# Full 128-row tiles for the 32 sample tokens in the memory attention and in the gated token mixing

A Trainium2 kernel in Tile, reviewed for correctness before it was run.

## The reference

~~~python
import jax, jax.numpy as jnp
from jax import lax
import numpy as np
D_MODEL = 2048
BATCH = 1
SEQ = 512
DEPTH = 1
DEC_BATCH = 1
DEC_SEQ = 32
PAST_LEN = 128
CHUNK = 64
MEM_LEN = 256
RET_HEADS = 8
RET_HEAD_DIM = 128
RET_WIDTH = RET_HEADS * RET_HEAD_DIM
GMLP_GROUPS = 4
GMLP_GROUP_DIM = 128
GMLP_WIDTH = GMLP_GROUPS * GMLP_GROUP_DIM
GMLP_CHUNK = 128
XA_HEADS = 4
XA_HEAD_DIM = 128
XA_WIDTH = XA_HEADS * XA_HEAD_DIM
MIX_WIDTH = RET_WIDTH + GMLP_WIDTH + XA_WIDTH
IN_WIDTH = 4 * RET_WIDTH + 3 * GMLP_WIDTH + 2 * XA_WIDTH
ROPE_BASE = 10000.0
EPS = 1e-6
kernel_name = "hybrid_retention_gmlp_memxattn_stream_step"
def rmsnorm(x, g):
    x32 = x.astype(jnp.float32)
    y = x32 * lax.rsqrt(jnp.mean(x32 * x32, axis=-1, keepdims=True) + EPS)
    return (y * g.astype(jnp.float32)).astype(x.dtype)
def layernorm(x, g):
    x32 = x.astype(jnp.float32)
    mu = jnp.mean(x32, axis=-1, keepdims=True)
    var = jnp.mean(jnp.square(x32 - mu), axis=-1, keepdims=True)
    return ((x32 - mu) * lax.rsqrt(var + EPS) * g.astype(jnp.float32)).astype(x.dtype)
def rope(x, pos):
    dh = x.shape[-1]
    inv_freq = ROPE_BASE ** (-jnp.arange(0, dh, 2, dtype=jnp.float32) / dh)
    ang = pos.astype(jnp.float32)[:, None] * inv_freq[None, :]
    cos = jnp.cos(ang)[None, :, None, :]
    sin = jnp.sin(ang)[None, :, None, :]
    x32 = x.astype(jnp.float32)
    x1, x2 = x32[..., : dh // 2], x32[..., dh // 2:]
    return jnp.concatenate([x1 * cos - x2 * sin, x1 * sin + x2 * cos], axis=-1)
def retention_block(q, k, v, S0, log_gamma):
    L = q.shape[1]
    idx = jnp.arange(L, dtype=jnp.float32)
    diff = idx[:, None] - idx[None, :]
    causal = diff >= 0
    decay = jnp.where(causal[None], jnp.exp(log_gamma[:, None, None] * jnp.where(causal, diff, 0.0)[None]), 0.0)
    scores = jnp.einsum('bihd,bjhd->bhij', q, k) * decay[None]
    o_intra = jnp.einsum('bhij,bjhe->bihe', scores, v)
    q_decay = jnp.exp(log_gamma[None, :] * (idx[:, None] + 1.0))
    o_cross = jnp.einsum('bihd,bhde->bihe', q, S0) * q_decay[None, :, :, None]
    k_decay = jnp.exp(log_gamma[None, :] * (L - 1.0 - idx[:, None]))
    S_new = jnp.exp(log_gamma * L)[None, :, None, None] * S0 + jnp.einsum(
        'bjhd,bjhe->bhde', k * k_decay[None, :, :, None], v)
    return o_intra + o_cross, S_new
def retention_forward(q, k, v, S0, log_gamma):
    B, L, H, Dh = q.shape
    blk = CHUNK if L % CHUNK == 0 else L
    n = L // blk
    def to_blocks(t):
        return jnp.moveaxis(t.reshape(B, n, blk, H, t.shape[-1]), 1, 0)
    def step(S, qkv):
        qb, kb, vb = qkv
        o, S_next = retention_block(qb, kb, vb, S, log_gamma)
        return S_next, o
    S_final, o = lax.scan(step, S0.astype(jnp.float32), (to_blocks(q), to_blocks(k), to_blocks(v)))
    o = jnp.moveaxis(o, 0, 1).reshape(B, L, H, v.shape[-1])
    return o, S_final
def head_groupnorm(o, g):
    mu = jnp.mean(o, axis=-1, keepdims=True)
    var = jnp.mean(jnp.square(o - mu), axis=-1, keepdims=True)
    B, L, H, D = o.shape
    return ((o - mu) * lax.rsqrt(var + EPS)).reshape(B, L, H * D) * g.astype(jnp.float32)
def memory_kv(mem, g_mem, w_mem_kv):
    B, M, _ = mem.shape
    kv = rmsnorm(mem, g_mem) @ w_mem_kv
    mk, mv = jnp.split(kv, 2, axis=-1)
    return mk.reshape(B, M, XA_HEADS, XA_HEAD_DIM), mv.reshape(B, M, XA_HEADS, XA_HEAD_DIM)
def hybrid_layer(x, pos, S0, mem_k, mem_v, g_norm, w_in, g_ret, g_gmlp, w_s, b_s, w_out):
    B, L, _ = x.shape
    h = rmsnorm(x, g_norm)
    proj = h @ w_in
    cuts = [RET_WIDTH, 2 * RET_WIDTH, 3 * RET_WIDTH, 4 * RET_WIDTH,
            4 * RET_WIDTH + GMLP_WIDTH, 4 * RET_WIDTH + 2 * GMLP_WIDTH, 4 * RET_WIDTH + 3 * GMLP_WIDTH,
            4 * RET_WIDTH + 3 * GMLP_WIDTH + XA_WIDTH]
    rq, rk, rv, rg, gu, gv, gg, aq, ag = jnp.split(proj, cuts, axis=-1)
    rq = rope(rq.reshape(B, L, RET_HEADS, RET_HEAD_DIM), pos)
    rk = rope(rk.reshape(B, L, RET_HEADS, RET_HEAD_DIM), pos) * (RET_HEAD_DIM ** -0.5)
    rv = rv.reshape(B, L, RET_HEADS, RET_HEAD_DIM).astype(jnp.float32)
    log_gamma = jnp.log(1.0 - 2.0 ** (-5.0 - jnp.arange(RET_HEADS, dtype=jnp.float32)))
    ro, S_new = retention_forward(rq, rk, rv, S0, log_gamma)
    ro = head_groupnorm(ro, g_ret).astype(x.dtype) * jax.nn.silu(rg)
    gv_n = layernorm(gv, g_gmlp)
    blk = GMLP_CHUNK if L % GMLP_CHUNK == 0 else L
    n = L // blk
    vb = gv_n.reshape(B, n, blk, GMLP_GROUPS, GMLP_GROUP_DIM)
    w_mask = jnp.tril(w_s[:, :blk, :blk])
    s = jnp.einsum('gij,bnjgc->bnigc', w_mask, vb) + b_s[:, :blk].T[None, None, :, :, None]
    go = gu * s.reshape(B, L, GMLP_WIDTH) * jax.nn.silu(gg)
    aq = aq.reshape(B, L, XA_HEADS, XA_HEAD_DIM).astype(jnp.float32)
    sc = jnp.einsum('blhd,bmhd->bhlm', aq, mem_k.astype(jnp.float32)) * (XA_HEAD_DIM ** -0.5)
    p = jax.nn.softmax(sc, axis=-1)
    ao = jnp.einsum('bhlm,bmhd->blhd', p, mem_v.astype(jnp.float32)).reshape(B, L, XA_WIDTH)
    ao = ao.astype(x.dtype) * jax.nn.silu(ag)
    out = x + jnp.concatenate([ro, go, ao], axis=-1) @ w_out
    return out, S_new, gv_n
def setup_inputs(seed: int = 0) -> dict:
    key = jax.random.key(seed)
    ks = jax.random.split(key, 20)
    f32 = jnp.float32
    nrm = lambda k, shape, scale: jax.random.normal(k, shape, f32) * scale
    return {
        "x_prompt": nrm(ks[0], (BATCH, SEQ, D_MODEL), 1.0),
        "x_sample": nrm(ks[1], (DEC_BATCH, DEC_SEQ, D_MODEL), 1.0),
        "mem_prompt": nrm(ks[2], (BATCH, MEM_LEN, D_MODEL), 1.0),
        "state_ret": nrm(ks[3], (DEPTH, DEC_BATCH, RET_HEADS, RET_HEAD_DIM, RET_HEAD_DIM), 0.5),
        "cache_mem_k": nrm(ks[4], (DEPTH, DEC_BATCH, MEM_LEN, XA_HEADS, XA_HEAD_DIM), 1.0),
        "cache_mem_v": nrm(ks[5], (DEPTH, DEC_BATCH, MEM_LEN, XA_HEADS, XA_HEAD_DIM), 1.0),
        "g_norm": 1.0 + nrm(ks[6], (DEPTH, D_MODEL), 0.02),
        "w_in": nrm(ks[7], (DEPTH, D_MODEL, IN_WIDTH), D_MODEL ** -0.5),
        "g_ret": 1.0 + nrm(ks[8], (DEPTH, RET_WIDTH), 0.02),
        "g_gmlp": 1.0 + nrm(ks[9], (DEPTH, GMLP_WIDTH), 0.02),
        "w_s": nrm(ks[10], (DEPTH, GMLP_GROUPS, GMLP_CHUNK, GMLP_CHUNK), GMLP_CHUNK ** -0.5),
        "b_s": 1.0 + nrm(ks[11], (DEPTH, GMLP_GROUPS, GMLP_CHUNK), 0.02),
        "g_mem": 1.0 + nrm(ks[12], (DEPTH, D_MODEL), 0.02),
        "w_mem_kv": nrm(ks[13], (DEPTH, D_MODEL, 2 * XA_WIDTH), D_MODEL ** -0.5),
        "w_out": nrm(ks[14], (DEPTH, MIX_WIDTH, D_MODEL), MIX_WIDTH ** -0.5),
        "g_final": 1.0 + nrm(ks[15], (D_MODEL,), 0.02),
    }
def reference(x_prompt, x_sample, mem_prompt, state_ret, cache_mem_k, cache_mem_v,
              g_norm, w_in, g_ret, g_gmlp, w_s, b_s, g_mem, w_mem_kv, w_out, g_final):
    b_p, l_p, _ = x_prompt.shape
    l_s = x_sample.shape[1]
    pos_p = jnp.arange(l_p, dtype=jnp.int32)
    pos_s = PAST_LEN + jnp.arange(l_s, dtype=jnp.int32)
    hp, hs = x_prompt, x_sample
    sp_list, mk_list, mv_list, ss_list, vs_list = [], [], [], [], []
    for l in range(DEPTH):
        mk, mv = memory_kv(mem_prompt, g_mem[l], w_mem_kv[l])
        S0p = jnp.zeros((b_p, RET_HEADS, RET_HEAD_DIM, RET_HEAD_DIM), jnp.float32)
        hp, Sp, _ = hybrid_layer(hp, pos_p, S0p, mk, mv, g_norm[l], w_in[l], g_ret[l],
                                 g_gmlp[l], w_s[l], b_s[l], w_out[l])
        hs, Ss, vs = hybrid_layer(hs, pos_s, state_ret[l], cache_mem_k[l], cache_mem_v[l],
                                  g_norm[l], w_in[l], g_ret[l], g_gmlp[l], w_s[l], b_s[l], w_out[l])
        sp_list.append(Sp)
        mk_list.append(mk)
        mv_list.append(mv)
        ss_list.append(Ss)
        vs_list.append(vs)
    y_prompt = rmsnorm(hp, g_final)
    y_sample = rmsnorm(hs, g_final)
    return (y_prompt, y_sample, jnp.stack(sp_list), jnp.stack(mk_list), jnp.stack(mv_list),
            jnp.stack(ss_list), jnp.stack(vs_list))
_first_inputs = setup_inputs
def setup_inputs(seed=0):
    import zlib
    import numpy as np
    out = dict(_first_inputs(seed))
    spreads = {}
    factors = {}
    for name, (base, spread) in spreads.items():
        noise = np.random.default_rng([zlib.crc32(name.encode()), seed]).standard_normal(out[name].shape)
        drawn = base * np.exp(spread * noise) if base else spread * noise
        out[name] = __import__('jax').numpy.asarray(drawn.astype(out[name].dtype))
    for name, factor in factors.items():
        out[name] = (out[name] * factor).astype(out[name].dtype)
    return out
_narrow_inputs = setup_inputs
def setup_inputs(seed=0):
    out = dict(_narrow_inputs(seed))
    wider = {'g_ret': 9.13, 'g_gmlp': 3.22, 'b_s': 11.68, 'g_mem': 3.26, 'g_final': 3.09}
    for name, times in wider.items():
        mean = out[name].mean()
        out[name] = (mean + times * (out[name] - mean)).astype(out[name].dtype)
    return out
_drawn_inputs = setup_inputs
def setup_inputs(seed=0):
    import zlib
    import numpy as np
    out = dict(_drawn_inputs(seed))
    spreads = {}
    factors = {}
    for name, (base, spread) in spreads.items():
        noise = np.random.default_rng([zlib.crc32(name.encode()), seed]).standard_normal(out[name].shape)
        drawn = base * np.exp(spread * noise) if base else spread * noise
        out[name] = __import__('jax').numpy.asarray(drawn.astype(out[name].dtype))
    for name, factor in factors.items():
        out[name] = (out[name] * factor).astype(out[name].dtype)
    return out
~~~

## The kernel before

This version passed the check below.

Parts that the change does not touch are left out, as marked.

~~~python
from contextlib import ExitStack
from itertools import chain, zip_longest
import concourse.bass as bass
import concourse.tile as tile
from concourse import mybir
from concourse._compat import with_exitstack
F32 = mybir.dt.float32
F32R = mybir.dt.float32r
AF = mybir.ActivationFunctionType
ALU = mybir.AluOpType
AX = mybir.AxisListType
P = 128
D = 2048
KT = 16
TP = 512
TS = 32
T = TP + TS
TH = T // 2
RH = 8
GG = 4
XH = 4
MEM = 256
EPS = 1e-6
DH = 128
KS = 8
GAMMA = [1.0 - 2.0 ** (-5.0 - h) for h in range(RH)]
C_RQ, C_RK, C_RV, C_RG = 0, 1024, 2048, 3072
C_GU, C_GV, C_GG, C_AQ, C_AG = 4096, 4608, 5120, 5632, 6144
PAIRS = ([(f"xa{h}", C_AQ + h * P, C_AG + h * P) for h in range(XH)]
# ... lines 30 to 32 left out
NO = 8
CAT = (["xa0", "xa1", "xa2", "xa3", "r4", "r5", "g0", "g2"] + ["r0", "r1", "r2", "r3", "r6", "r7", "g1", "g3"])
ORDER = [n for n, _, _ in PAIRS] + [f"o{i}" for i in range(NO)]
K_ID, K_TRI, K_KA, K_KD, K_KS, K_QD, K_QD2, K_COS, K_SIN, K_ALL = (
    0, 128, 256, 264, 272, 280, 288, 296, 840, 1384)
G_MEM, G_NORM, G_RET, G_FIN, G_ALL = 0, KT, 2 * KT, 2 * KT + RH, 3 * KT + RH
def constant_table():
# ... lines 40 to 44 left out
    t[:, K_TRI:K_TRI + P] = (j[:, None] <= j[None, :]).astype(f)
    pos = np.concatenate([np.arange(TP), 128 + np.arange(TS)]).astype(f)
    inv = np.power(f(10000.0), -np.arange(0, DH, 2, dtype=f) / f(DH)).astype(f)
    ang = (pos[None, :] * inv[:, None]).astype(f).astype(np.float64)
# ... lines 49 to 56 left out
    t[:, K_KD:K_KD + RH] = s * g ** (P - 1 - jj)
    t[:, K_KS:K_KS + RH] = s * g ** (TS - 1 - jj)
    t[:, K_QD:K_QD + RH] = g ** (jj + 1)
    t[:, K_QD2:K_QD2 + RH] = g ** (2 * (jj + 1))
    return t
@with_exitstack
def step_kernel(ctx: ExitStack, tc: tile.TileContext, a, o):
    nc = tc.nc
    fixed = [True]
    def put(instruction):
        if fixed[0]:
            tc.keep_in_program_order(instruction)
    def copy(out, in_, scale=1.0):
        put(nc.scalar.activation(out=out, in_=in_, func=AF.Copy, scale=scale))
    def tt(out, in0, in1, op):
        put(nc.vector.tensor_tensor(out=out, in0=in0, in1=in1, op=op))
    def stt(out, in0, scalar, in1, op0, op1):
        put(nc.vector.scalar_tensor_tensor(out=out, in0=in0, scalar=scalar, in1=in1, op0=op0, op1=op1))
    def matmul(out, lhsT, rhs, start, stop, **more):
        put(nc.tensor.matmul(out, lhsT=lhsT, rhs=rhs, start=start, stop=stop, **more))
    const = ctx.enter_context(tc.tile_pool(name="const", bufs=1))
    wp = ctx.enter_context(tc.tile_pool(name="wp", bufs=3))
    ap = ctx.enter_context(tc.tile_pool(name="ap", bufs=1))
    dp = ctx.enter_context(tc.tile_pool(name="dp", bufs=1, space=bass.MemoryType.DRAM))
    pmm = ctx.enter_context(tc.tile_pool(name="pmm", bufs=2, space=bass.MemoryType.PSUM))
    psm = ctx.enter_context(tc.tile_pool(name="psm", bufs=2, space=bass.MemoryType.PSUM))
    ct = const.tile([P, K_COS], F32, name="ct")
    gall = const.tile([P, G_ALL], F32, name="gall")
    gm, gn = gall[:, G_MEM:G_MEM + KT], gall[:, G_NORM:G_NORM + KT]
    gret, gfin = gall[:, G_RET:G_RET + RH], gall[:, G_FIN:G_FIN + KT]
    mhalf = const.tile([P, 8], F32, name="mhalf")
    ones = const.tile([P, P], F32, name="ones")
    ident = ct[:, K_ID:K_ID + P]
    tri = ct[:, K_TRI:K_TRI + P]
    cat = [dp.tile([P, 2, KS, TH], F32, name=f"cat{i}") for i in range(2)]
    cats = {b: dp.tile([P, KS, TH], F32, name=f"cat{b}") for b in ("S1", "S2", "S3", "S4")}
# ... lines 93 to 97 left out
    def acc(tag, name):
        return pmm.tile([P, 512], F32, tag=tag, name=name)
    def small(name):
        return psm.tile([P, 1024], F32, tag="sm", name=name)
    def tokens(t):
        return P if t < 4 else TS
    def token_tiles(t0, t1):
        return [(t, min(t + P, t1)) for t in range(t0, t1, P)]
    def rsqrt(out, in_, n):
        nc.gpsimd.tensor_tensor(out=out, in0=in_, in1=mhalf[0:n, 0:1].to_broadcast([n, in_.shape[1]]), op=ALU.pow)
    def split(hi, lo, src):
        copy(hi, src)
        tt(lo, src, hi.bitcast(F32), ALU.subtract)
    A = {}
    def new_block(b, name):
        at = "S3" if b == "21" else b
        if b == "S4":
            t = ap.tile([P, 2, KS, TH], F32R, tag="S4", name=f"{name}S4")
            A[b] = [t[:, 0], t[:, 1]]
        else:
            A[b] = [ap.tile([P, KS, TH], F32R, tag=f"{at}{u}", name=f"{name}{b}{u}") for u in "hl"]
        return A[b]
    def raw_weight(name):
        return wp.tile([P, KS, 2, P], F32, tag="raw", name=name, bufs=3)
    def unit(name, shape=None):
        shape = shape or [P, KS, P]
        return (wp.tile(shape, F32R, tag="whi", name=f"h_{name}", bufs=3), wp.tile(shape, F32R, tag="wlo", name=f"l_{name}", bufs=3))
    W = {}
    def load_half(i, half):
        if i < len(ORDER):
            w = W.setdefault(ORDER[i], {})
            if half not in w:
                if i + half == 0:
                    w[half] = ap.tile([P, KS, 2, P], F32, tag="S3h", name="wxa0_0")
                else:
                    w[half] = raw_weight(f"w{ORDER[i]}_{half}")
                nc.sync.dma_start(out=w[half].rearrange("p k b c -> p (k b c)"), in_=a["w"][i, half])
    def sources(name, key):
        w = W[name]
        r1, r2 = w[0], w[1]
        if key == "t2":
            tt(r1[:, :, 0, :], r1[:, :, 1, :], r1[:, :, 0, :], ALU.subtract)
            w["T2"] = wp.tile([P, KS, P], F32, tag="tmp", name=f"{name}T2", bufs=1)
# ... lines 141 to 150 left out
    SEVEN = ("11", "21", "t2", "t1", "t3", "22", "t4")
    FOUR = {"xa0": (), "o0": ("11", "12", "21", "22"),
# ... lines 153 to 155 left out
    def begin():
        if len(begun) < len(units):
# ... lines 158 to 161 left out
            u = unit(f"{name}{key}")
            copy(u[0], src)
            begun.append((src, u))
    def ahead():
# ... lines 166 to 174 left out
    def multiply(ps, w, x, start, middle=None):
        for k in range(KS):
            if middle and k == 3:
                middle()
            for j, (ww, xx) in enumerate(((w[0], x[0]), (w[0], x[1]), (w[1], x[0]))):
                matmul(ps[:, 0:TH], lhsT=ww[:, k, :], rhs=xx[:, k, :], start=start and k == 0 and j == 0,
                                 stop=k == KS - 1 and j == 2, skip_group_check=True)
    def product(ps, name, key, b, start, middle=None):
        ahead()
        multiply(ps, W[name][key], A[b], start, middle)
    def part(name):
        return wp.tile([P, TH], F32, tag="part", name=name, bufs=3)
    def project(name, make, other=iter(()), drain=True):
        i = ORDER.index(name)
        load_half(i + 1, 0)
        x0 = make(f"{name}_0")
        y, x = acc("Y", f"{name}y"), acc("X", f"{name}x")
        product(y, name, "11", "11", True)
        u1 = part(f"{name}u1")
        copy(u1, y[:, 0:TH])
        next(other, None)
        product(x, name, "21", "12", True)
        tt(x0[:, 0:TH], u1, x[:, 0:TH], ALU.add)
        next(other, None)
        product(y, name, "t2", "S2", False)
        u2 = part(f"{name}u2")
        copy(u2, y[:, 0:TH])
        next(other, None)
        z = acc("X", f"{name}z")
        product(z, name, "t1", "S1", True)
        p5 = part(f"{name}p5")
        copy(p5, z[:, 0:TH])
        next(other, None)
        product(y, name, "t3", "S3", False)
# ... lines 209 to 215 left out
        product(y, name, "t4", "22", False)
        copy(x0[:, TH:T], y[:, 0:TH])
        if drain:
            for _ in other:
# ... lines 220 to 224 left out
    def silu2(x, th):
        put(nc.scalar.activation(out=th, in_=x, func=AF.Tanh, scale=0.5))
        stt(x, th, 1.0, x, ALU.add, ALU.mult)
    def token_sums(ps, at, x, tiles, start, stop):
        for i, (t0, t1) in enumerate(tiles):
            matmul(ps[0:t1 - t0, at + i:at + i + 1], lhsT=x[:, t0:t1], rhs=ones[:, 0:1], start=start and i == 0, stop=stop,
                             skip_group_check=True)
    def token_factors(sums, name):
        n, m = sums.shape
        r = const.tile([P, 8], F32, tag="factors", name=name, bufs=2)
        put(nc.vector.tensor_scalar(out=r[0:n, 0:m], in0=sums, scalar1=1.0 / D, scalar2=EPS, op0=ALU.mult, op1=ALU.add))
        rsqrt(r[0:n, 0:m], r[0:n, 0:m], n)
        return r
    def diagonals(r, n, m, pool, name):
        d = pool.tile([n, m, n], F32, name=name)
        tt(d, ident[0:n, 0:n].unsqueeze(1).to_broadcast([n, m, n]), r[0:n, 0:m].unsqueeze(2).to_broadcast([n, m, n]),
           ALU.mult)
        return d
    def to_all_partitions(ps, d):
        n, m, _ = d.shape
        for i in range(0, m, 4):
            k = min(4, m - i)
            matmul(ps[:, i * n:(i + k) * n], lhsT=ones[0:n, :], rhs=d[0:n, i:i + k].rearrange("p i t -> p (i t)"),
                   start=True, stop=True)
    nc.scalar.dma_start(out=gall, in_=a["gains"])
    nc.vector.memset(mhalf, -0.5)
    nc.vector.memset(ones, 1.0)
    warm = small("warm")
    for _ in range(11):
        matmul(warm[:, 0:P], lhsT=ones, rhs=ones, start=True, stop=True)
    def plain(name, end, between):
        ps = {}
# ... lines 257 to 265 left out
    with tc.tile_pool(name="mkv", bufs=1, reuse_waits="tile") as mkv, ExitStack() as ctx_x:
        mkT_p = mkv.tile([P, XH, MEM], F32, name="mkT_p")
        mv_p = mkv.tile([P, 2, 512], F32, name="mv_p")
        pb = ctx_x.enter_context(tc.tile_pool(name="pb", bufs=1, reuse_waits="tile"))
        with tc.tile_pool(name="pa", bufs=1, reuse_waits="tile") as pa:
            mem = [ap.tile([P, KS, MEM], F32, tag=f"12{u}", name=f"mem{u}") for u in "hl"]
            mm = [[ap.tile([P, KS, MEM], F32R, tag=f"S{2 - i}{u}", name=f"mm{i}{u}") for u in "hl"] for i in range(2)]
            rm_bc = pa.tile([P, MEM], F32, name="rm_bc")
            r_bc = pa.tile([P, T], F32, name="r_bc")
            xk = [ap.tile([P, 2, KS, TH], F32, tag="S4", name="x0"), pb.tile([P, 2, KS, TH], F32, name="x1")]
            ssx = pa.tile([P, 6], F32, name="ssx")
# ... lines 277 to 280 left out
            def load_kv(which, q, pieces=1, tag=None):
                if tag:
                    r = ap.tile([P, 4, 512], F32, tag=tag, name=f"{which}{q}")
                else:
                    r = wp.tile([P, 4, 512], F32, tag="raw", name=f"{which}{q}", bufs=3)
# ... lines 286 to 304 left out
            def load_tokens(t):
                n = tokens(t)
                if t < 4:
                    xt[t] = ap.tile([P, D], F32, tag=("S3h", "S3l", "11h", "11l")[t], name=f"xt{t}")
                    nc.sync.dma_start(out=xt[t], in_=a["x"][t * P:t * P + n])
                else:
                    xt[t] = (wp.tile([TS, D // 2], F32, tag="tmp", name="xt4a", bufs=1),
                             const.tile([TS, D // 2], F32, tag="cs", name="xt4b"))
                    for i, x in enumerate(xt[t]):
                        nc.sync.dma_start(out=x, in_=a["x"][t * P:t * P + n, i * D // 2:(i + 1) * D // 2])
            def square_x(t):
                if t < 4:
                    put(nc.scalar.activation(out=xt[t], in_=xt[t], func=AF.Square, accum_out=ssx[:, t:t + 1]))
                else:
                    for i, x in enumerate(xt[t]):
                        put(nc.scalar.activation(out=x, in_=x, func=AF.Square, accum_out=ssx[0:TS, t + i:t + i + 1]))
                    tt(ssx[0:TS, t:t + 1], ssx[0:TS, t:t + 1], ssx[0:TS, t + 1:t + 2], ALU.add)
            def block(b, src):
                hi, lo = new_block(b, "A")
# ... lines 324 to 349 left out
            load_x(12, 16)
            put(nc.vector.memset(ssx, 1.0))
            ku = {}
            def square_mem(u, n):
                i, ks = u // 4, slice(u % 4 * 2, u % 4 * 2 + 2 * n)
                put(nc.scalar.activation(out=mem[i][:, ks], in_=mem[i][:, ks], func=AF.Square))
            def key_unit(u):
                i, k0 = u // 4, u % 4 * 2
                if u < 8:
                    w, src = unit(f"k{u}", [P, 2, 512]), wk[u // 2][:, u % 2 * 2:u % 2 * 2 + 2]
                    if u:
                        copy(w[0], src)
                    for k in (k0, k0 + 1):
                        copy(mm[i][0][:, k], mem[i][:, k], scale=gm[:, KS * i + k:KS * i + k + 1])
                    if not u:
                        copy(w[0], src)
                    tt(w[1], src, w[0].bitcast(F32), ALU.subtract)
                    for k in (k0, k0 + 1):
# ... lines 368 to 395 left out
            def value(v, part=None):
                for k in range(2 * v, 2 * v + 2) if part is None else (2 * v + part,):
                    for m in range(2):
                        for j, (mi, wi) in enumerate(((0, 0), (0, 1), (1, 0))):
# ... lines 400 to 425 left out
            to_all_partitions(ps, d)
            copy(r_bc, ps[:, 0:T])
            value(4, 1)
            square_mem(6, 2)
            scale_x(0, 0, 4)
            value_unit(6)
            for h in range(XH):
                copy(mkT_p[:, h], kps[h][:, 0:MEM])
            value(5)
            value_unit(7)
# ... lines 436 to 440 left out
            first = const.tile([P, 2, T], F32, tag="cs", name="Xxa0")
# ... lines 442 to 444 left out
            def first_products(i, c, g):
# ... lines 446 to 450 left out
                if i:
                    copy(pair[c][:, g * TH:(g + 1) * TH], fps[c, g][:, 0:TH])
            load_half(1, 0)
            load_half(1, 1)
# ... lines 455 to 466 left out
            ps = small("rm_ps")
            token_sums(ps, 512, part0, mem_tiles, True, False)
            token_sums(ps, 512, part1, mem_tiles, False, True)
            rm = token_factors(ps[:, 512:514], "rm")
            tt(h21, h21, h22, ALU.add)
            d = diagonals(rm, P, 2, pa, "rm_d")
            ahead()
            block("S1", h21)
            first_products(1, 0, 1)
            for m in range(2):
                copy(mv_p[:, m], vps[:, m * 512:(m + 1) * 512], scale=rm[:, m:m + 1])
            first_products(1, 1, 1)
            to_all_partitions(ps, d)
            copy(rm_bc, ps[:, 0:MEM])
            tt(h22, h22, h11, ALU.subtract)
            for h in range(XH):
                tt(mkT_p[:, h], mkT_p[:, h], rm_bc, ALU.mult)
            block("S2", h22)
            first_products(1, 0, 0)
            nc.sync.dma_start(out=o["cache_k"], in_=mkT_p)
            nc.sync.dma_start(out=o["cache_v"].rearrange("(m p) c -> p m c", p=P), in_=mv_p)
            first_products(1, 1, 0)
            def last_sums():
                block("S3", h11)
                yield
                tt(h12, h12, h22, ALU.subtract)
                yield
                block("S4", h12)
                put(nc.vector.tensor_scalar(out=gret, in0=gret, scalar1=0.5, scalar2=None, op0=ALU.mult))
                yield
            sums_left = last_sums()
        with tc.tile_pool(name="px", bufs=1, reuse_waits="tile") as px:
            def attend(h, aq, sg):
                hs = slice(h * P, (h + 1) * P)
                mkT_s = px.tile([P, MEM], F32, tag="mk", name=f"mk{h}")
                nc.sync.dma_start(out=mkT_s, in_=a["ck"][:, h])
                silu2(sg, px.tile([P, T], F32, tag="th", name=f"xth{h}"))
                yield
                pr = px.tile([P, 5, MEM], F32, tag="pr", name=f"pr{h}")
                st = px.tile([P, 3, 5], F32, tag="st", name=f"st{h}", bufs=2)
                for (t0, t1) in ((0, 4), (4, 5)):
                    n = tokens(t0)
                    ps = small(f"sc{h}_{t0}")
                    for t in range(t0, t1):
                        matmul(ps[0:n, (t - t0) * MEM:(t - t0 + 1) * MEM],
                                         lhsT=aq[:, t * P:t * P + n], rhs=mkT_p[:, h] if t < 4 else mkT_s, start=True, stop=True)
                    put(nc.vector.tensor_reduce(
                        out=st[0:n, 0, t0:t1],
                        in_=ps[0:n, 0:(t1 - t0) * MEM].rearrange("p (t m) -> p t m", m=MEM),
                        axis=AX.X, op=ALU.max, negate=True))
                    put(nc.vector.tensor_scalar(out=st[0:n, 0, t0:t1], in0=st[0:n, 0, t0:t1], scalar1=DH ** -0.5,
                                            scalar2=None, op0=ALU.mult))
                    for t in range(t0, t1):
                        put(nc.scalar.activation(out=pr[0:n, t, :], in_=ps[0:n, (t - t0) * MEM:(t - t0 + 1) * MEM],
                                             func=AF.Exp, bias=st[0:n, 0, t:t + 1], scale=DH ** -0.5,
                                             accum_out=st[0:n, 1, t:t + 1]))
                    put(nc.vector.reciprocal(out=st[0:n, 2, t0:t1], in_=st[0:n, 1, t0:t1]))
                    put(nc.vector.tensor_scalar(out=st[0:n, 2, t0:t1], in0=st[0:n, 2, t0:t1], scalar1=0.5, scalar2=None,
                                                op0=ALU.mult))
                    for t in range(t0, t1):
                        copy(pr[0:n, t, :], pr[0:n, t, :], scale=st[0:n, 2, t:t + 1])
                yield
                yield
                mv_s = px.tile([P, 2, P], F32, tag="mk", name=f"mv{h}")
                nc.sync.dma_start(out=mv_s, in_=a["cv"][:, :, hs])
                pT = []
                for m in range(2):
                    ps = small(f"pT_ps{h}_{m}")
                    for t in range(5):
                        n = tokens(t)
                        put(nc.tensor.transpose(ps[:, t * P:t * P + n], pr[0:n, t, m * P:(m + 1) * P], ident[0:n, 0:n]))
                    pT.append(px.tile([P, T], F32, tag=("pT", "th")[m], name=f"pT{h}{m}"))
                    copy(pT[m], ps[:, 0:T])
                yield
                ps = small(f"ao{h}")
                for m in range(2):
                    matmul(ps[:, 0:TP], lhsT=mv_p[:, m, hs], rhs=pT[m][:, 0:TP], start=(m == 0), stop=(m == 1))
                for m in range(2):
                    matmul(ps[:, TP:T], lhsT=mv_s[:, m], rhs=pT[m][:, TP:T], start=(m == 0), stop=(m == 1))
                tt(sg, ps[:, 0:T], sg, ALU.mult)
                keep(f"xa{h}", sg)
            other = sums_left
            for h in range(XH):
                other = chain(other, attend(h, *pair))
                if h + 1 < XH:
                    pair = project(f"xa{h + 1}", lambda name: px.tile([P, T], F32, tag="X", name=f"X{name}", bufs=3), other, False)
                    fixed[0] = False
            for _ in other:
                pass
    with tc.tile_pool(name="pr", bufs=1, reuse_waits="tile") as pr_:
        stats = [pr_.tile([P, 5, 8], F32, name=f"stats{i}") for i in range(2)]
        for s_ in stats:
            nc.vector.memset(s_, 1.0)
        def tmp(name):
            return pr_.tile([P, 5, P], F32, tag="tmp", name=name, bufs=3)
        def flat(t):
            return t.rearrange("p t e -> p (t e)")[:, 0:T]
        cs = const.tile([P, 2, T], F32, tag="cs", name="cs")
        nc.scalar.dma_start(out=cs, in_=a["table"][:, K_COS:].rearrange("p (u t) -> p u t", u=2))
        cos, sin = cs[:, 0, :], cs[:, 1, :]
        def rope(x, name):
            sw = flat(tmp(f"sw_{name}"))
            copy(sw[0:64], x[64:128])
            copy(sw[64:128], x[0:64])
            tt(x, x, cos, ALU.mult)
            tt(sw, sw, sin, ALU.mult)
            tt(x, x, sw, ALU.add)
        first_k = pr_.tile([P, 5, P], F32, tag="kn", name="kN0")
        first_v = pr_.tile([P, 5, P], F32, tag="v", name="vN0", bufs=2)
        qk_places = [pr_.tile([P, 5, P], F32, name=f"qk_{i}") for i in range(4)]
        vg_places = [pr_.tile([P, 5, P], F32, name=f"vg_{i}") for i in range(3)]
        for x in qk_places + vg_places:
            nc.gpsimd.memset(x[:, 4, TS:P], 0.0)
        kept = {}
        def scores(h, q, k):
# ... lines 582 to 587 left out
            for t in range(5):
                nc.tensor.matmul(ps[:, t * P:(t + 1) * P], lhsT=k[:, t, :], rhs=q[:, t, :], start=True, stop=True)
            sT = tmp(f"sT{h}")
            stt(sT, ps[:, 0:5 * P].rearrange("p (t i) -> p t i", t=5), ct[:, K_KA + h:K_KA + h + 1],
# ... lines 592 to 594 left out
            for t in range(5):
                nc.tensor.transpose(pk[:, t * P:(t + 1) * P], k[:, t, :], ident)
            kN = pr_.tile([P, 5, P], F32, tag="kn", name=f"kN{h}") if h else first_k
            copy(kN[:, 0:4, :], pk[:, 0:512].rearrange("p (t e) -> p t e", t=4), scale=ct[:, K_KD + h:K_KD + h + 1])
            copy(kN[:, 4, :], pk[:, 512:640], scale=ct[:, K_KS + h:K_KS + h + 1])
            kept[h] = (q, sT, kN)
        def retain(h, x, sg):
# ... lines 602 to 606 left out
            for t in range(5):
                nc.tensor.transpose(pv[:, t * P:(t + 1) * P], x[:, t, :], ident)
            v = pr_.tile([P, 5, P], F32, tag="v", name=f"vN{h}", bufs=2) if h else first_v
            copy(v, pv[:, 0:5 * P].rearrange("p (t e) -> p t e", t=5))
            yield
            pu = small(f"pu{h}")
            for t in range(5):
                nc.tensor.matmul(pu[:, t * P:(t + 1) * P], lhsT=kN[:, t, :], rhs=v[:, t, :], start=True, stop=True)
            S = pr_.tile([P, 6, P], F32, tag="S", name=f"S{h}")
            nc.sync.dma_start(out=S[:, 4, :], in_=a["state_ret"][h])
            copy(S[:, 0, :], pu[:, 0:P])
            for t in range(1, 4):
                stt(S[:, t, :], S[:, t - 1, :], gam ** P, pu[:, t * P:(t + 1) * P], ALU.mult, ALU.add)
            stt(S[:, 5, :], S[:, 4, :], gam ** TS, pu[:, 512:640], ALU.mult, ALU.add)
            nc.sync.dma_start(out=o["state_p"][h], in_=S[:, 3, :])
            nc.sync.dma_start(out=o["state_s"][h], in_=S[:, 5, :])
# ... lines 623 to 625 left out
            for t in range(5):
                nc.tensor.matmul(po[:, t * P:(t + 1) * P], lhsT=sT[:, t, :], rhs=v[:, t, :], start=True, stop=(t == 0))
                if t > 0:
                    nc.tensor.matmul(po[:, t * P:(t + 1) * P], lhsT=q[:, t, :], rhs=S[:, t - 1 if t < 4 else 4, :],
                                     start=False, stop=True)
            s_ = stats[h % 2]
            bn = pr_.tile([P, 5, 6], F32, tag="bn", name=f"bn{h}", bufs=2)
            for t in range(5):
                n = tokens(t)
                nc.vector.bn_stats(out=bn[0:n, t, :], in_=po[0:n, t * P:(t + 1) * P])
                nc.vector.bn_aggr(out=s_[0:n, t, 0:2], in_=bn[0:n, t, :])
# ... lines 637 to 648 left out
            for t in range(5):
                nc.tensor.transpose(pt[:, t * P:(t + 1) * P], on[:, t, :], ident)
            sg = flat(sg)
            stt(sg, pt[:, 0:T], gret[:, h:h + 1], sg, ALU.mult, ALU.mult)
# ... lines 653 to 659 left out
            project(f"vg{h}", in_place(vg_places, h), chain(other, scores(h, q, k)))
            other = retain(h, x, sg)
        gv0 = const.tile([P, 2, T], F32, tag="cs", name="Xgv0")
        gvT = list(project("gv0", lambda name: gv0[:, int(name[-1]), :], other, False))
    with tc.tile_pool(name="pg", bufs=1, reuse_waits="tile") as pg:
        gg_bc = pg.tile([P, 512], F32, name="gg_bc")
        bs_bc = pg.tile([P, 512], F32, name="bs_bc")
        wsT = pg.tile([P, GG, P], F32, name="wsT")
        nc.sync.dma_start(out=wsT, in_=a["wsT"])
        nc.scalar.dma_start(out=gg_bc, in_=a["g_gmlp"].to_broadcast([P, 512]))
        nc.scalar.dma_start(out=bs_bc, in_=a["b_s"].to_broadcast([P, 512]))
        def make(name):
            return pg.tile([P, T], F32, tag="X", name=f"X{name}", bufs=5)
        def cat_sums(k):
            c = pg.tile([P, 2, 2, TH], F32, tag="c", name=f"cats{k}", bufs=2)
            for i in range(2):
                nc.sync.dma_start(out=c[:, i], in_=cat[i][:, :, k])
            b11, b21, b12, b22 = (c[:, i, g] for i in range(2) for g in range(2))
            sums(b11, b21, b12, b22, (b22, b11, b21, b12))
            for b, x in zip(("S1", "S2", "S3", "S4"), (b22, b11, b21, b12)):
                nc.sync.dma_start(out=cats[b][:, k], in_=x)
        def sums(b11, b21, b12, b22, out):
            s1, s2, s3, s4 = out
            tt(s1, b21, b22, ALU.add)
            tt(s3, b11, b21, ALU.subtract)
            tt(s2, s1, b11, ALU.subtract)
            tt(s4, b12, s2, ALU.subtract)
        def in_turn(*steps):
            for step in steps:
                for f in step:
                    f()
                yield
        gvT += project("gv1", make, together(other, in_turn((), (lambda: cat_sums(0),), (), (lambda: cat_sums(1),))))
        gvN = pg.tile([P, 5, 512], F32, name="gvN")
        tt(wsT, wsT, tri.unsqueeze(1).to_broadcast([P, GG, P]), ALU.mult)
        def rows_of_v():
            stats = {}
            for t in range(6):
                if t < 5:
                    n = tokens(t)
                    pv = small(f"gv{t}")
                    for g in range(GG):
                        nc.tensor.transpose(pv[0:n, g * P:(g + 1) * P], gvT[g][:, t * P:t * P + n], ident)
                    bn = pg.tile([P, 12], F32, tag="bn", name=f"gbn{t}", bufs=2)
                    nc.vector.bn_stats(out=bn[0:n, 0:6], in_=pv[0:n, 0:512])
                    nc.vector.bn_aggr(out=bn[0:n, 6:8], in_=bn[0:n, 0:6])
                    nc.vector.tensor_scalar(out=bn[0:n, 8:9], in0=bn[0:n, 7:8], scalar1=EPS, scalar2=None, op0=ALU.add)
                    rsqrt(bn[0:n, 9:10], bn[0:n, 8:9], n)
                    stats[t] = pv, bn
                if t > 0:
                    (pv, bn), n = stats.pop(t - 1), tokens(t - 1)
                    stt(bn[0:n, 10:11], bn[0:n, 6:7], -1.0, bn[0:n, 9:10], ALU.mult, ALU.mult)
                    nc.scalar.activation(out=gvN[0:n, t - 1, :], in_=pv[0:n, 0:512], func=AF.Identity,
                                         bias=bn[0:n, 10:11], scale=bn[0:n, 9:10])
                    tt(gvN[0:n, t - 1, :], gvN[0:n, t - 1, :], gg_bc[0:n], ALU.mult)
                yield
            nc.sync.dma_start(out=o["state_v"], in_=gvN[0:TS, 4, :])
        K7 = KS - 1
        def load_block(b):
            hi, lo = new_block(b, "C")
            src = cats[b] if b in cats else cat[int(b[1]) - 1][:, int(b[0]) - 1]
            nc.sync.dma_start(out=lo[:, 0:K7].bitcast(F32), in_=src[:, 0:K7])
        def split_block(b):
            hi, lo = A[b]
            for u in (slice(0, 4), slice(4, K7)):
                split(hi[:, u], lo[:, u], lo[:, u].bitcast(F32))
        def split_last(b, x):
            split(A[b][0][:, K7], A[b][1][:, K7], x)
        def load(b):
            return lambda: load_block(b)
        def cut(b):
            return lambda: split_block(b)
        def total(k):
            return lambda: cat_sums(k)
        gates = {}
        def gate_steps(g, gu, gate):
            silu2(gate, pg.tile([P, T], F32, tag="th", name=f"gth{g}"))
            sp = small(f"sp{g}")
            for t in range(5):
                n = tokens(t)
                nc.tensor.matmul(sp[:, t * P:t * P + n], lhsT=gvN[0:n, t, g * P:(g + 1) * P], rhs=wsT[0:n, g, 0:n],
                                 start=True, stop=True)
            yield
            s = pg.tile([P, T], F32, tag="s", name=f"s{g}")
            b = bs_bc[:, g * P:(g + 1) * P]
            tt(s[:, 0:TP].rearrange("p (t i) -> p t i", t=4), sp[:, 0:TP].rearrange("p (t i) -> p t i", t=4),
               b.unsqueeze(1).to_broadcast([P, 4, P]), ALU.add)
            tt(s[:, TP:T], sp[:, TP:T], b[:, 0:TS], ALU.add)
            stt(gu, gu, 0.5, s, ALU.mult, ALU.mult)
            tt(gate, gu, gate, ALU.mult)
            gates[g] = gate
            if g < 2:
                keep(f"g{g}", gate)
            yield
        others = [together(rows_of_v(), in_turn((), (total(2),), (), (total(3),))),
                  in_turn((), (), (total(4),), (), (), (total(5),)),
                  in_turn((), (), (), (total(6),)),
                  in_turn((load("11"),), (load("12"), cut("11")), (load("S2"),), (load("S1"),), (load("21"),),
                          (load("S4"), cut("21")))]
        steps = iter(())
        for g in range(GG):
            gu, gate = project(f"gg{g}", make, together(steps, others[g]))
            steps = gate_steps(g, gu, gate)
        load_block("22")
        split_last("11", gates[2][:, 0:TH])
        split_last("21", gates[2][:, TH:T])
        for _ in steps:
            pass
        zfirst = const.tile([P, 2, 2, TH], F32, tag="cs", name="z0")
        x7 = {f"{g + 1}{i + 1}": gates[2 + i][:, g * TH:(g + 1) * TH] for i in range(2) for g in range(2)}
        nc.sync.dma_start(out=zfirst, in_=a["xH"][:, :, 0:2])
        s7 = pg.tile([P, 4, TH], F32, tag="c", name="s7", bufs=2)
        def between(j):
            if j == 0:
                split_last("12", x7["12"])
# ... lines 775 to 799 left out
        z0 = dp.tile([P, 2, 2, TH], F32, name="z0d")
        nc.sync.dma_start(out=z0, in_=zfirst)
    with tc.tile_pool(name="po", bufs=1, reuse_waits="tile") as po_:
        zT = po_.tile([P, 2, KT, TH], F32, name="zT")
        ss = const.tile([P, 2, T], F32, tag="cs", name="ss")
        def squares(fp, g, cols=(0, 1)):
            ts = slice(g * TH, (g + 1) * TH)
            for c in cols:
                z = zT[:, g, 2 * fp + c]
                if fp == 0:
                    nc.scalar.activation(out=ss[:, c, ts], in_=z, func=AF.Square)
                else:
                    s = part(f"sq{fp}{c}{g}")
                    nc.scalar.activation(out=s, in_=z, func=AF.Square)
                    tt(ss[:, c, ts], ss[:, c, ts], s, ALU.add)
                copy(z, z, scale=gfin[:, 2 * fp + c:2 * fp + c + 1])
        TQ = TH // 4
        class Finish:
# ... lines 818 to 832 left out
        def last_square(c, g):
            s = po_.tile([P, T], F32, tag="last", name=f"last{c}{g}", bufs=1)
            z = zT[:, g, 2 * NO - 2 + c]
            tt(s[:, g * TH:(g + 1) * TH], z, z, ALU.mult)
            copy(z, z, scale=gfin[:, 2 * NO - 2 + c:2 * NO - 1 + c])
            return s
        def join(g):
# ... lines 840 to 842 left out
        for fp in range(1, NO):
# ... lines 844 to 851 left out
            y, x = acc("Y", f"{name}y"), acc("X", f"{name}x")
            product(y, name, "11", "11", True)
            add(0, 0, y)
            product(x, name, "21", "12", True)
            add(0, 0, x)
            if fp == 1:
# ... lines 858 to 861 left out
            x = acc("X", f"{name}z")
            product(x, name, "t1", "S1", True)
            add(1, 1, x)
            if fp < NO - 1:
# ... lines 866 to 873 left out
                squares(fp, 1)
            else:
                f0, f1 = Finish(0), Finish(1)
                squares(fp, 0, (0,))
# ... lines 878 to 881 left out
                def sums0():
                    f0.sum(ss[:, 0], True, False)
                    f0.sum(s, False, True)
                product(y, name, "t3", "S3", False, sums0)
                f0.factors()
# ... lines 887 to 891 left out
                f0.rows(4, 8)
                f1.sum(ss[:, 0], True, False)
                add(0, 1, y)
                s = last_square(0, 1)
                f1.sum(s, False, True)
                f0.rows(8, 12)
                f1.factors()
                f0.rows(12, 16)
                f1.spread()
                for k in (0, 2, 4, 8, 12):
                    f1.rows(k, k + (2 if k < 4 else 4))
_OUTS = [("y", (P, 2, KT, TH)), ("state_p", (RH, P, P)), ("cache_k", (P, XH, MEM)), ("cache_v", (MEM, 512)),
         ("state_s", (RH, P, P)), ("state_v", (TS, 512))]
def laid_out(i):
    import numpy as np
# ... lines 907 to 923 left out
    r["state_ret"] = np.ascontiguousarray(i["state_ret"][0, 0])
    r["wsT"] = np.ascontiguousarray(i["w_s"][0].transpose(2, 0, 1))
    r["b_s"] = np.ascontiguousarray(i["b_s"][0].reshape(1, 512))
    r["g_gmlp"] = np.ascontiguousarray(i["g_gmlp"][0].reshape(1, 512))
# ... lines 928 to 930 left out
def kernel(**inputs):
# ... lines 932 to 936 left out
    for name, v in laid_out({k: np.asarray(v) for k, v in inputs.items()}).items():
        arrays[f"in_{name}"] = v
        a[name] = nc.dram_tensor(f"in_{name}", v.shape, mybir.dt.from_np(v.dtype), kind="ExternalInput").ap()
    for name, shape in _OUTS:
        o[name] = nc.dram_tensor(f"out_{name}", shape, F32, kind="ExternalOutput").ap()
# ... lines 942 to 945 left out
    y = r["y"].transpose(1, 3, 2, 0).reshape(T, D)
    return (y[0:TP].reshape(1, TP, D), y[TP:T].reshape(1, TS, D), r["state_p"].reshape(1, 1, RH, P, P),
            r["cache_k"].transpose(2, 1, 0).reshape(1, 1, MEM, XH, P), r["cache_v"].reshape(1, 1, MEM, XH, P),
            r["state_s"].reshape(1, 1, RH, P, P), r["state_v"].reshape(1, 1, TS, 512))
~~~

## The change

The 32 sample tokens form a short fifth tile next to four full prompt tiles, which gives the PE array partial shapes. The change makes that tile 128 rows in the attention's scores, softmax and transposes and in the token mixing product. In the attention it takes the last 128 query columns, so that the sample tokens fall in rows 96 to 127, and it places the transposed tile first in PSUM so that one contiguous copy keeps exactly the 544 wanted columns. In the token mixing the unused rows of `gvN` are zeroed once, so that a full 128-by-128 product gives the sample result in its first 32 columns.

~~~diff
--- before.py
+++ after.py
@@ -504,13 +504,14 @@
                 yield
                 pr = px.tile([P, 5, MEM], F32, tag="pr", name=f"pr{h}")
                 st = px.tile([P, 3, 5], F32, tag="st", name=f"st{h}", bufs=2)
                 for (t0, t1) in ((0, 4), (4, 5)):
-                    n = tokens(t0)
+                    n = P
                     ps = small(f"sc{h}_{t0}")
                     for t in range(t0, t1):
                         matmul(ps[0:n, (t - t0) * MEM:(t - t0 + 1) * MEM],
-                                         lhsT=aq[:, t * P:t * P + n], rhs=mkT_p[:, h] if t < 4 else mkT_s, start=True, stop=True)
+                                         lhsT=aq[:, t * P:(t + 1) * P] if t < 4 else aq[:, T - P:T],
+                                         rhs=mkT_p[:, h] if t < 4 else mkT_s, start=True, stop=True)
                     put(nc.vector.tensor_reduce(
                         out=st[0:n, 0, t0:t1],
                         in_=ps[0:n, 0:(t1 - t0) * MEM].rearrange("p (t m) -> p t m", m=MEM),
                         axis=AX.X, op=ALU.max, negate=True))
@@ -532,18 +533,18 @@
                 pT = []
                 for m in range(2):
                     ps = small(f"pT_ps{h}_{m}")
                     for t in range(5):
-                        n = tokens(t)
-                        put(nc.tensor.transpose(ps[:, t * P:t * P + n], pr[0:n, t, m * P:(m + 1) * P], ident[0:n, 0:n]))
+                        u = (t + 1) % 5
+                        put(nc.tensor.transpose(ps[:, u * P:(u + 1) * P], pr[:, t, m * P:(m + 1) * P], ident))
                     pT.append(px.tile([P, T], F32, tag=("pT", "th")[m], name=f"pT{h}{m}"))
-                    copy(pT[m], ps[:, 0:T])
+                    copy(pT[m], ps[:, P - TS:5 * P])
                 yield
                 ps = small(f"ao{h}")
                 for m in range(2):
-                    matmul(ps[:, 0:TP], lhsT=mv_p[:, m, hs], rhs=pT[m][:, 0:TP], start=(m == 0), stop=(m == 1))
+                    matmul(ps[:, 0:TP], lhsT=mv_p[:, m, hs], rhs=pT[m][:, TS:T], start=(m == 0), stop=(m == 1))
                 for m in range(2):
-                    matmul(ps[:, TP:T], lhsT=mv_s[:, m], rhs=pT[m][:, TP:T], start=(m == 0), stop=(m == 1))
+                    matmul(ps[:, TP:T], lhsT=mv_s[:, m], rhs=pT[m][:, 0:TS], start=(m == 0), stop=(m == 1))
                 tt(sg, ps[:, 0:T], sg, ALU.mult)
                 keep(f"xa{h}", sg)
             other = sums_left
             for h in range(XH):
@@ -690,8 +691,9 @@
                     f()
                 yield
         gvT += project("gv1", make, together(other, in_turn((), (lambda: cat_sums(0),), (), (lambda: cat_sums(1),))))
         gvN = pg.tile([P, 5, 512], F32, name="gvN")
+        nc.gpsimd.memset(gvN[:, 4, :], 0.0)
         tt(wsT, wsT, tri.unsqueeze(1).to_broadcast([P, GG, P]), ALU.mult)
         def rows_of_v():
             stats = {}
             for t in range(6):
@@ -735,10 +737,9 @@
         def gate_steps(g, gu, gate):
             silu2(gate, pg.tile([P, T], F32, tag="th", name=f"gth{g}"))
             sp = small(f"sp{g}")
             for t in range(5):
-                n = tokens(t)
-                nc.tensor.matmul(sp[:, t * P:t * P + n], lhsT=gvN[0:n, t, g * P:(g + 1) * P], rhs=wsT[0:n, g, 0:n],
+                nc.tensor.matmul(sp[:, t * P:(t + 1) * P], lhsT=gvN[:, t, g * P:(g + 1) * P], rhs=wsT[:, g, :],
                                  start=True, stop=True)
             yield
             s = pg.tile([P, T], F32, tag="s", name=f"s{g}")
             b = bs_bc[:, g * P:(g + 1) * P]
~~~

## The check

The check is the build for the chip, then a run in the instruction-level simulator with its race detector on. The run must end, and the outputs must be finite and agree with the reference within bounds. The ways it can end:

A. it passes
B. a data race: two accesses to the same memory (SBUF, PSUM or DRAM) that nothing orders, a PSUM bank conflict among them
C. a semaphore race: a wait that different increments can meet, or an increment or clear that is not ordered with a wait and can change what the wait sees
D. deadlock or hang: instructions wait on each other for ever, whether the build finds the cycle, the simulator stops, or the run times out
E. NaN or inf turns up in an output or on the way
F. wrong values: finite, but they differ from the reference by more than the check allows
G. a read of memory that was never written or still holds another tile's data, or an access out of bounds
H. the build refuses the kernel: no space, an operand or instruction that the hardware rules do not allow, or a check of the builder such as low-precision accumulation
I. the chip stops the program with an error

## The review, before the run

**Column bookkeeping in the attention (highest risk).** T is 544, so `aq[:, T - P:T]` is columns 416 to 543. Rows 0–95 of tile 4 are prompt tokens 416–511 and rows 96–127 are the sample tokens.
- With `u = (t + 1) % 5`, tile 4 goes to PSUM columns 0–127 and tiles 0–3 go to 128–639. The sample tokens therefore sit at 96–127.
- `copy(pT[m], ps[:, P - TS:5 * P])` reads 96–639, which is 544 columns and matches the `[P, T]` tile.
- After the copy, `pT[m][:, 0:TS]` is the sample and `pT[m][:, TS:T]` is the prompt in order. The two `ao` products use exactly these slices with `mv_s` and `mv_p`. Their outputs still land at `0:TP` and `TP:T`, so `tt(sg, ps[:, 0:T], sg, ALU.mult)` is unchanged.

**Uninitialised reads in the attention.** With `n = P`, the scores, the negated maximum, the Exp, its row sum, the reciprocal and the rescale all cover 128 rows for t = 4. The transpose of `pr[:, t, ...]` reads only written rows. Every PSUM column from 0 to 639 is written before the copy.

**Extra rows.** Rows 0–95 of tile 4 pair prompt queries with the sample keys. Each row subtracts its own maximum, so the exponentials stay finite and each sum is at least about 1. The resulting columns 0–95 are never copied out.

**PSUM.** `small` gives `[P, 1024]`, two banks.
- Transposed blocks u = 0–3 fill the first bank and u = 4 starts the second at column 512, so no output crosses a bank.
- Clearing the written bits with each new start leaves neighbouring data alone, as the Trainium skill's "PSUM — Partial Sum Buffer" states. These blocks do not accumulate across one another.
- The two `ao` groups are in different banks: columns 0–511 and 512–543.
- The copy already spanned both banks before, with `ps[:, 0:T]`.

**`gvN` padding.** `nc.gpsimd.memset(gvN[:, 4, :], 0.0)` covers all 128 partitions of the sample slot. The activation in `rows_of_v` then overwrites `gvN[0:TS, 4]`, and the `gg_bc` multiply follows on the same rows.
- Tile orders memset, activation, multiply and matmul, because the regions overlap.
- Tiles 0–3 have n = 128, so they are fully written.
- GpSimd writes SBUF here, not PSUM, so the engine is allowed.

**Value of the mixing product.** For t = 4 the contraction runs over 128 rows, but rows 32–127 of `gvN` are zero and `wsT` is finite and loaded whole. Columns 0–31 equal the old result. The sum is written to `sp` columns 512–639, and only `sp[:, TP:T]` is read.

**Slots and deadlock.** `gvN` is the only tile of its tag.
- Its first write moves earlier, from the activation to the memset. The memset may wait for tiles of the closed `pr` pool.
- Their last users come from `retain`. They are issued before the memset, because `project("gv1", ...)` keeps `drain=True` and exhausts `other`.
- The GpSimd `rsqrt` for the mixing comes later and does not feed that wait.
- The slot waits for `mk`, `pr`, `th` and `pT` keep their order. The fixed-order instructions have the same count, engines and program positions.

**Semaphores.** None are written by hand. Tile derives the waits from the widened access patterns.

**Left-over names.** `n` is no longer defined in the matmul loop of `gate_steps`, and nothing there uses it. In `attend`, every remaining `n` is the new `P`. Tile sizes do not change, so space does not change.

**DMA outputs.** `state_v` still reads `gvN[0:TS, 4, :]`, which holds the real rows only.

**Least trust:** the GpSimd memset into space reused from the `pr` pool, because its placement depends on the scheduler. The pattern already exists in `nc.gpsimd.memset(x[:, 4, TS:P], 0.0)`, on tiles of a pool opened the same way.

Chances: A 93%, B 1%, C 0.5%, D 1.5%, E 0.5%, F 1.5%, G 1%, H 0.9%, I 0.1%.

Forecast: A.

## The result

The version passed the check. It also gave the right result on a Trainium2 chip.

## Which parts matter

Each of these was run through the same check:

- the change without its part at lines 512 to 512 (from `lhsT=aq[:, t * P:t * P + n], rhs=mkT_p[:, h] if t < 4 else mkT_s, star`) of the kernel before: was refused by the build ("IndexError: slice (Some(512), Some(640), None) for dimension 1 is out of range [0, 544] for [128, 544] /   line 943, in kernel: step_kernel(tc, a, o) /   line 552, in step_kernel: pair = project(f"xa{h + 1}", lambda name: px.tile([P, T], F32, tag="X", name=f"X{name}", bufs=3), other, False)")
- the change without its part at lines 543 to 545 (from `matmul(ps[:, 0:TP], lhsT=mv_p[:, m, hs], rhs=pT[m][:, 0:TP], start=(m `) of the kernel before: gave wrong values ("output 0 (1, 512, 2048): relative error 3.056e-02 (under 2e-2 is asked for); farthest at (0, 394, 400): 1.526414155960083 for 1.320563793182373 / output 1 (1, 32, 2048): relative error 2.899e-02 (under 2e-2 is asked for); farthest at (0, 17, 607): -1.0230392217636108 for -0.8770881295204163 / output 2 (1, 1, 8, 128, 128): relative error 2.836e-06 (under 2e-2 is asked for); farthest at (0, 0, 5, 66, 37): 0.4034925103187561 for 0.40359461307525635")
- the change without its part at lines 694 to 694 (from `tt(wsT, wsT, tri.unsqueeze(1).to_broadcast([P, GG, P]), ALU.mult)`) of the kernel before: read memory that it had not written, or went out of bounds ("RuntimeError: Attempt to read data for sbuf tensor gvN_6378 (id: 644) accessed memory that's potentially conflicting with /   - S7_5956 (line 616, id: 603)")

## Why

The outputs keep their numbers because every widened read covers written rows, every consumer follows the new column order, and every surplus column is dropped before it reaches an output.

**Queries of tile 4.** T is 544, so a plain 128-wide slice for t = 4 would be columns 512 to 640. `aq[:, T - P:T]` takes 416 to 543 instead, which puts the sample tokens in rows 96–127. With the old slice kept beside `n = P`, the build refused: "slice (Some(512), Some(640), None) for dimension 1 is out of range [0, 544] for [128, 544]". That run shows the old start cannot be kept on this 544-column tile once n is 128.

**The 96 surplus rows.** They pair prompt queries with sample keys. The reduction, both scalings, the Exp, `accum_out` and the reciprocal share the one `n`, so `st` is filled on all 128 rows of column 4 before it serves as bias or scale. Each row subtracts its own maximum, so the surplus rows are finite. This matters because the reciprocal and the rescaling read every row.

**Column order after the transposes.** `u = (t + 1) % 5` puts tile 4 in PSUM columns 0–127 and tiles 0–3 in 128–639. `copy(pT[m], ps[:, P - TS:5 * P])` takes columns 96–639, which is 544 columns: 32 sample columns, then 512 prompt columns. The two `ao` products must follow that order.

With their old slices, prompt token 394 would take the weights of token 362, and the sample would take those of prompt tokens 480–511. That run gave wrong values: relative error 3.056e-02 on output 0 and 2.899e-02 on output 1. Output 2, a retention state that the attention does not feed, stayed at 2.836e-06. The slip reads only written memory, so only the comparison caught it.

**Padding of `gvN`.** `rows_of_v` writes only 32 rows of tile 4, while the new product reads 128. Without `nc.gpsimd.memset(gvN[:, 4, :], 0.0)` the run stopped on a read of `gvN_6378` "potentially conflicting with" `S7_5956`. That name matches the S tile of `retain` for h = 7, so the bytes still belonged to an earlier tile. The memset overlaps the activation's rows 0–31 and comes first in the code, so Tile puts the activation after it; the reverse order would have zeroed the sample rows of `state_v`.

**Value of the mixing product.** The constant table sets `tri` to one where j <= i, and `tt(wsT, wsT, tri...)` masks `wsT` with it. For output columns 0–31, rows 32–127 of `wsT` are therefore already zero. The memset makes those rows legal to read and finite; any other finite value would give the same columns 0–31. Columns 32–127 of the block land in `sp` 544–639, and of this block only `sp[:, TP:T]` is read.

**Slots.** The memset moves `gvN`'s first write earlier, into space an S tile had used. `project("gv1", ...)` drains its generator before the memset is traced. The build found no cycle and the run ended.

**Not settled.** The new transpose order without the new copy, the old narrow product in `gate_steps` beside the memset, and a memset placed after the activation were not run. Nothing shown measures whether the change is faster.

## On a chip

The version also gave the right result on a Trainium2 chip, so the question of values is closed for that run. The simulator's refusal in the run without the memset is a rule about stale bytes, and what a chip would return there was not run. By the code, finite stale bytes would leave columns 0–31 unchanged, because the masked `wsT` rows are zero.

## The review in hindsight

The forecast of A was right. The deciding step was the column count: tile 4 at PSUM 0–127, sample at 96–127, a copy of 96–639, then `0:TS` and `TS:T` in the products. The run with the old product slices confirms that this bookkeeping carries the result. The review also saw that the memset lands in space of the closed `pr` pool, and the run without it named an S tile there.

Two right explanations could have said more. The review rested the value of the sample mixing on the zeroed rows of `gvN`, which is enough; it did not mention that `tri` already zeroes rows 32–127 of `wsT` for the columns that are read. The memset is needed for a legal, finite read rather than for the value. The review also stated that the surplus softmax rows are finite and that their columns are never copied out, without saying that the finiteness matters because the reciprocal and the rescaling read those rows.

## What to carry to other kernels

When a short tile is widened to full rows, list each read that grows and find the write that covers the new rows. The run without the memset failed exactly there. When a layout is permuted on the way, check every consumer against the new column ranges, because a stale slice can read written memory and then shows only as wrong values. For an end-aligned slice, work out which rows hold the wanted data and carry that offset through to the last use.
